# A change to a kernel

A Trainium2 kernel in Tile for eight cores. Each change is traced through the code before it is run; then its result is given, and at the end why.

## The inputs

From the reference program:

~~~python
D_MODEL = 1024
BATCH = 1
SEQ = 512
DEPTH = 1
CHUNK = 64
MIX_WIDTH = D_MODEL
A_HEADS = 8
A_KV_HEADS = 2
A_HEAD_DIM = 64
A_WIDTH = A_HEADS * A_HEAD_DIM
WINDOW = 128
WINDOW_CHUNKS = max(1, round(WINDOW / CHUNK))
B_HEADS = 4
B_KEY_DIM = 128
B_VAL_DIM = 128
B_WIDTH = B_HEADS * B_VAL_DIM
ROPE_BASE = 10000.0
GN_EPS = 1e-5
REL_BUCKETS = 32
REL_MAX_DIST = 128
N_GROUPS = 4
EXPERTS_PER_GROUP = 4
N_EXPERTS = N_GROUPS * EXPERTS_PER_GROUP
TOP_K_IN_GROUP = 2
D_EXPERT = 512
RMS_EPS = 1e-6
IN_SPLITS = [A_WIDTH, A_KV_HEADS * A_HEAD_DIM, A_KV_HEADS * A_HEAD_DIM,
             B_HEADS * B_KEY_DIM, B_HEADS * B_KEY_DIM, B_WIDTH, B_WIDTH]
IN_COLS = sum(IN_SPLITS)
kernel_name = "hymba_swa_sink_retention_hier_moe"
_drawn_inputs = setup_float32
def setup_float32(seed: int = 0) -> dict:
    key = jax.random.key(0)
    ks = jax.random.split(key, 17)
    f = jnp.float32
    nrm = lambda k, shape, s: jax.random.normal(k, shape, f) * s
    return {
        "x": nrm(ks[0], (BATCH, SEQ, D_MODEL), 1.0),
        "norm1_g": 1.0 + nrm(ks[1], (DEPTH, D_MODEL), 0.01),
        "w_in": nrm(ks[2], (DEPTH, D_MODEL, IN_COLS), D_MODEL ** -0.5),
        "attn_sinks": nrm(ks[3], (DEPTH, A_HEADS), 0.5),
        "rel_bias": nrm(ks[4], (REL_BUCKETS, A_HEADS), 0.5),
        "ret_gn_g": 1.0 + nrm(ks[5], (DEPTH, B_WIDTH), 0.01),
        "w_out": nrm(ks[6], (DEPTH, MIX_WIDTH, D_MODEL), MIX_WIDTH ** -0.5),
        "norm2_g": 1.0 + nrm(ks[7], (DEPTH, D_MODEL), 0.01),
        "router_group_w": nrm(ks[8], (DEPTH, D_MODEL, N_GROUPS), D_MODEL ** -0.5),
        "router_group_b": nrm(ks[9], (DEPTH, N_GROUPS), 0.01),
        "router_expert_w": nrm(ks[10], (DEPTH, D_MODEL, N_EXPERTS), D_MODEL ** -0.5),
        "router_expert_b": nrm(ks[11], (DEPTH, N_EXPERTS), 0.01),
        "w_gate": nrm(ks[12], (DEPTH, N_EXPERTS, D_MODEL, D_EXPERT), D_MODEL ** -0.5),
        "w_up": nrm(ks[13], (DEPTH, N_EXPERTS, D_MODEL, D_EXPERT), D_MODEL ** -0.5),
        "w_down": nrm(ks[14], (DEPTH, N_EXPERTS, D_EXPERT, D_MODEL), D_EXPERT ** -0.5),
        "final_norm_g": 1.0 + nrm(ks[15], (D_MODEL,), 0.01),
    }
def setup_float32(seed=0):
    import zlib
    import numpy as np
    out = dict(_drawn_inputs(seed))
    spreads = {}
    factors = {'norm1_g': 3.044,
     'attn_sinks': 64.0,
     'ret_gn_g': 5.344,
     'norm2_g': 4.455,
     'router_group_b': 36.768,
     'router_expert_b': 16.765,
     'final_norm_g': 32.846}
    for name, (base, spread) in spreads.items():
        noise = np.random.default_rng([zlib.crc32(name.encode()), seed]).standard_normal(out[name].shape)
        drawn = base * np.exp(spread * noise) if base else spread * noise
        out[name] = __import__('jax').numpy.asarray(drawn.astype(out[name].dtype))
    for name, factor in factors.items():
        out[name] = (out[name] * factor).astype(out[name].dtype)
    return out
def setup_inputs():
    return {k: jnp.asarray(v).astype(jnp.bfloat16) for k, v in setup_float32(0).items()}
~~~

## The kernel

This version passes the check below. Lines that stand in the diff are not repeated here, as marked.

~~~python
import math
import numpy as np
from concourse import mybir
import concourse.bass as bass
F32 = mybir.dt.float32
BF = mybir.dt.bfloat16
I32 = mybir.dt.int32
ALU = mybir.AluOpType
ACT = mybir.ActivationFunctionType
AX = mybir.AxisListType
CORES = ("core_a", "core_b", "hbm")
CAP = 96
G8 = [list(range(8))]
def input_shard_spec():
    return {
        "w_gate": (None, CORES, None, None),
        "w_up": (None, CORES, None, None),
        "w_down": (None, CORES, None, None),
    }
def _bucket(rel):
    n = np.abs(rel)
    large = 8 + (
        np.log(np.maximum(n, 1).astype(np.float32) / np.float32(8))
        / np.float32(math.log(16))
        * np.float32(8)
    ).astype(np.int32)
    large = np.minimum(large, 15)
    return np.where(rel > 0, 16, 0) + np.where(n < 8, n, large)
def _tables():
    import ml_dtypes
    bf = ml_dtypes.bfloat16
    t = {}
    inv = (10000.0 ** (-np.arange(64, dtype=np.float32) / np.float32(64))).astype(np.float32)
    ang = (np.arange(512, dtype=np.float32)[:, None] * inv[None]).astype(np.float32)
    cos, sin = np.cos(ang.astype(np.float64)), np.sin(ang.astype(np.float64))
    cos2 = np.concatenate([cos, cos], axis=1)
    sin2 = np.concatenate([-sin, sin], axis=1)
    m = np.arange(128)[:, None]
    n = np.arange(128)[None, :]
    loc = np.arange(256.0)[:, None]
    rot = np.zeros((8, 128, 2, 2, 256), np.float32)
    dec = np.zeros((4, 128, 128), np.float32)
    col = np.zeros((8, 128, 2), np.float32)
    for c in range(8):
        h, half = c // 2, c % 2
        g = 1.0 - 2.0 ** (-5.0 - h)
        rows = slice(256 * half, 256 * half + 256)
        both = np.concatenate([cos2[rows], sin2[rows]], axis=1)
        kq = np.stack([both * g ** (255.0 - loc), both * g ** (loc + 1.0) * 128.0**-0.5], axis=1)
        rot[c] = kq.reshape(2, 128, 2, 256).transpose(1, 0, 2, 3)
        ok = (m // 64) <= (n // 64)
        dec[h] = np.where(ok, g ** (2.0 * np.maximum(m - n, 0) - 256.0), 0.0)
        col[c, :, 0] = half
        col[c, :, 1] = g**-256.0
    t["rot"] = rot
    t["dec"] = dec
    t["col"] = col
    rel = np.arange(-191, 128)
    t["onehot"] = (np.arange(32)[:, None] == _bucket(rel)[None, :]).astype(bf)
    q = 127 - np.arange(128)[:, None]
    cc = np.arange(192)[None, :]
    jw = cc - 64 * (q // 64)
    amask = np.zeros((2, 128, 2, 192), np.float32)
    amask[:] = np.where((jw >= 0) & (jw < 128), 0.0, -1e30)[None, :, None, :]
    amask[0, :, 0, 0:64] = -1e30
    t["amask"] = amask.astype(bf)
    p = np.arange(128)
    c32 = np.zeros((128, 256), np.float32)
    c32[:, 0:128] = np.eye(128)
    c32[:, 128:192] = p[:, None] % 64 == np.arange(64)[None, :]
    c32[:, 192:256] = 1.0
    t["c32"] = c32
    t["ij"] = np.concatenate([np.eye(128), np.eye(128)[::-1]], axis=1).astype(bf)
    cb = np.zeros((128, 4 * 128 + 256), np.float32)
    cb[:, 128:256] = p[:, None] < p[None, :]
    cb[:, 256:384] = 1.0
    cb[:, 384:512] = p[None, :]
    for a in range(4):
        for b in range(16):
            cb[np.arange(8) * 16 + b, 512 + a * 64 + a * 16 + b] = 1.0
    t["cb"] = cb.astype(bf)
    return t
def kernel(tc, ins, outs):
# ... lines 84 to 90 stand in the diff
    V, S, P, PE = nc.vector, nc.scalar, nc.gpsimd, nc.tensor
    from contextlib import ExitStack
    with ExitStack() as es:
        cp = es.enter_context(tc.sbuf_pool(name="cp", bufs=1))
        wp = es.enter_context(tc.sbuf_pool(name="wp", bufs=2))
        def T1(shape, dt, name, tag=None):
            return cp.tile(shape, dt, name=name, tag=tag or name)
        half = pid % 2
        duo = pid // 2
        ij = T1([128, 256], BF, "ij")
# ... lines 101 to 113 stand in the diff
        def load_win(src, dst, n):
            nc.sync.dma_start(out=win[:, :, dst : dst + n], in_=wv[:, :, bass.ds(src, n)])
        load_win(1280 + 128 * duo, 0, 128)
        load_win(1792 + 128 * duo, 128, 128)
        rot = T1([128, 2, 2, 256], F32, "rot")
        nc.sync.dma_start(out=rot[:], in_=T["rot"][bass.ds(pid, 1)].rearrange("o p t g c -> (o p) t g c"))
        c32 = T1([128, 256], F32, "c32")
        nc.sync.dma_start(out=c32[:], in_=T["c32"][:, :])
        load_win(768 + 128 * duo, 256, 128)
        load_win(128 * duo, 384, 128)
        load_win(512 + 64 * (pid // 4), 512, 64)
        load_win(640 + 64 * (pid // 4), 576, 64)
        load_win(2304 + 128 * duo, 640, 128)
        amask = T1([128, 2, 192], BF, "amask")
        P.dma_start(out=amask[:], in_=T["amask"][bass.ds(half, 1)].rearrange("o p t c -> (o p) t c"))
        col = T1([128, 2], F32, "col")
        P.dma_start(out=col[:], in_=T["col"][bass.ds(pid, 1)].rearrange("o p c -> (o p) c"))
        sinkb = T1([128, 2], BF, "sinkb")
        P.dma_start(out=sinkb[:], in_=ins["attn_sinks"][0:1, bass.ds(2 * duo, 2)].partition_broadcast(128))
        dec = T1([128, 128], F32, "dec")
        P.dma_start(out=dec[:], in_=T["dec"][bass.ds(duo, 1)].rearrange("o m n -> (o m) n"))
        gnb = T1([128, 128], BF, "gnb")
        P.dma_start(out=gnb[:], in_=ins["ret_gn_g"][0:1, bass.ds(128 * duo, 128)].partition_broadcast(128))
        identb = ij[:, 0:128]
        ident = c32[:, 0:128]
        mhalf = T1([128, 4], F32, "mhalf")
        V.memset(mhalf[:], -0.5)
        def rsqrt(o, i, eps):
            V.tensor_scalar(o, i, eps, None, ALU.add)
            P.tensor_tensor(o, o, mhalf[0 : o.shape[0], 0 : o.shape[1]], ALU.pow)
        fp_ctx = tc.psum_pool(name="fp", bufs=5)
        fp = fp_ctx.__enter__()
        pj_ctx = tc.psum_pool(name="pjp", bufs=3)
# ... lines 147 to 152 stand in the diff
        xl = T1([128, 8, 320], BF, "xl", "s2")
        ssq = T1([128, 3], F32, "ssq")
        rs1 = T1([128, 3], F32, "rs1")
# ... lines 156 to 171 stand in the diff
            PE.transpose(tp[:, 64:192], xt[:, 1, ks_], identb)
            PE.transpose(tp[:, 0:64], xt[0:64, 0, ks_], identb[0:64, 0:64])
            PE.transpose(tp[:, 192:320], xt[:, 2, ks_], identb)
            S.activation(xh[:, k, :], tp[:], ACT.Copy, scale=g1[:, k : k + 1])
            V.scalar_tensor_tensor(xl[:, k, :], tp[:], g1[:, k : k + 1], xh[:, k, :], ALU.mult, ALU.subtract)
        junk = wp.tile([128, 1024], BF, name="junk")
        S.activation(junk[:], xt[:, 2, :], ACT.Square, accum_out=ssq[:, 2:3])
        rsqrt(rs1[:, 2:3], ssq[:, 2:3], 1024e-6)
        junk = wp.tile([128, 1024], BF, name="junk")
        S.activation(junk[0:64], xt[0:64, 0, :], ACT.Square, accum_out=ssq[0:64, 0:1])
        rsqrt(rs1[0:64, 0:1], ssq[0:64, 0:1], 1024e-6)
        nsink = T1([128, 2], F32, "nsink")
        P.tensor_scalar(nsink[:], sinkb[:], -1.0, None, ALU.mult)
        gn = T1([128, 128], F32, "gn")
        P.tensor_scalar(gn[:], gnb[:], 0.5, None, ALU.mult)
        snd = T1([128, 2, 256], F32, "snd")
        vt = T1([128, 2, 128], F32, "vt")
        rk = T1([128, 2, 128], F32, "rk")
        rq = T1([128, 2, 128], F32, "rq")
        qT = T1([128, 2, 128], F32, "qT")
        kT = T1([128, 2, 128], F32, "kT")
        pa = T1([128, 3, 256], F32, "pa")
        aqT = T1([128, 256], F32, "aqT")
        akT = T1([128, 320], F32, "akT")
        va = T1([128, 3, 64], F32, "va")
        toks = (slice(0, 64), slice(64, 192), slice(192, 320))
        def proj(i, c0, c1, name):
            m = 64 if i == 0 else 128
            pj = pjp.tile([128, 512], F32, name=name, tag="pj")
            for k in range(8):
                for n, src in enumerate((xh, xl)):
                    PE.matmul(
                        pj[0:m, 0 : c1 - c0], lhsT=src[:, k, toks[i]], rhs=win[:, k, c0:c1],
                        start=k == 0 and n == 0, stop=k == 7 and n == 1,
                    )
            return pj
        def rotate(dst, src, r, tab):
            ta = wp.tile([128, 128], F32, name="ta")
            tb = wp.tile([128, 128], F32, name="tb")
            V.scalar_tensor_tensor(ta[:], src, r, tab[:, 0:128], ALU.mult, ALU.mult)
            V.scalar_tensor_tensor(tb[:, 0:64], src[:, 64:128], r, tab[:, 128:192], ALU.mult, ALU.mult)
            V.scalar_tensor_tensor(tb[:, 64:128], src[:, 0:64], r, tab[:, 192:256], ALU.mult, ALU.mult)
            V.tensor_tensor(dst, ta[:], tb[:], ALU.add)
        for t in range(2):
            pj = proj(t + 1, 0, 256, "pj1")
            r = rs1[:, t + 1 : t + 2]
            S.activation(vt[:, t, :], pj[:, 128:256], ACT.Copy, scale=r)
            rotate(rk[:, t, :], pj[:, 0:128], r, rot[:, t, 0, :])
        lst = PS([128, 2, 128], "lst")
        for t in range(2):
# ... lines 222 to 227 stand in the diff
        with tc.collective(replica_groups=G8, shared_outs=[rall[:]], sems=1) as cc:
            inc = cc.remote_dma_broadcast_einops(rall[:], lsum[:], remote_sem=cc.sems[0], repeat="R p f -> S p R f")
# ... lines 230 to 237 stand in the diff
            PE.transpose(tt[0:m, 0:n], src, ident[0:n, 0:n])
            if eng is S:
                S.copy(dst, tt[0:m, 0:n])
            else:
                V.tensor_copy(dst, tt[0:m, 0:n])
        sms, pts, os_, sts = [], [], [], []
        pj = proj(0, 512, 640, "pjh")
        S.activation(pa[0:64, 0, 128:192], pj[0:64, 0:64], ACT.Copy, scale=rs1[0:64, 0:1])
        S.copy(pa[0:64, 0, 192:256], pa[0:64, 0, 128:192])
        S.activation(va[0:64, 0, :], pj[0:64, 64:128], ACT.Copy, scale=rs1[0:64, 0:1])
        to_T(akT[:, 0:64], pa[0:64, 0, 128:256], S)
        for t in range(2):
            pj = proj(t + 1, 256, 576, "pj2")
            r = rs1[:, t + 1 : t + 2]
            S.activation(pa[:, t + 1, 0:192], pj[:, 128:320], ACT.Copy, scale=r)
            S.copy(pa[:, t + 1, 192:256], pa[:, t + 1, 128:192])
            rotate(rq[:, t, :], pj[:, 0:128], r, rot[:, t, 1, :])
            c = slice(128 * t, 128 * t + 128)
            to_T(aqT[:, c], pa[:, t + 1, 0:128], S)
            to_T(akT[:, 64 + 128 * t : 192 + 128 * t], pa[:, t + 1, 128:256], S)
            sa = [PS([128, 192], f"sa{h}") for h in range(2)]
            for h in range(2):
                PE.matmul(sa[h][:], lhsT=ij[:, 128:256], rhs=hm[:, t, h], start=True, stop=False)
            for h in range(2):
                hp_ = slice(64 * h, 64 * h + 64)
                PE.matmul(sa[h][:], lhsT=aqT[hp_, c], rhs=akT[hp_, 128 * t : 128 * t + 192], start=False, stop=True)
            pt_ = T1([128, 2, 256], F32, f"pt{t}")
            if t:
                P.memset(pt_[:, :, 0:64], 0.0)
            sm = T1([128, 16], F32, f"sm{t}")
            for h in range(2):
                V.tensor_reduce(sm[:, h : h + 1], sa[h][:], AX.X, ALU.max)
            V.scalar_tensor_tensor(sm[:, 2:4], sm[:, 0:2], -0.125, nsink[:], ALU.mult, ALU.min)
            for h in range(2):
                S.activation(pt_[:, h, 64:256], sa[h][:], ACT.Exp, bias=sm[:, 2 + h : 3 + h], scale=0.125, accum_out=sm[:, 4 + h : 5 + h])
            V.tensor_tensor(sm[:, 6:8], sm[:, 2:4], nsink[:], ALU.subtract)
            S.activation(sm[:, 8:10], sm[:, 6:8], ACT.Exp)
            V.tensor_tensor(sm[:, 10:12], sm[:, 4:6], sm[:, 8:10], ALU.add)
            V.reciprocal(sm[:, 12:14], sm[:, 10:12])
            sms.append(sm)
            to_T(kT[:, t, :], rk[:, t, :], V)
            to_T(qT[:, t, :], rq[:, t, :], S)
            sp_ = PS([128, 128], "sps")
            PE.matmul(sp_[:], lhsT=kT[:, t, :], rhs=qT[:, t, :], start=True, stop=True)
            sd = T1([128, 128], F32, f"sd{t}")
            V.tensor_tensor(sd[:], sp_[:], dec[:], ALU.mult)
            k0 = 64 if t == 0 else 0
            kk = 128 - k0
            pT = PS([128, 2, 2, 128], "pT")
            for h in range(2):
                PE.transpose(pT[0:kk, 0, h, :], pt_[:, h, k0:128], ident)
                PE.transpose(pT[:, 1, h, :], pt_[:, h, 128:256], ident)
            pTs = T1([128, 2, 2, 128], F32, f"pTs{t}")
            S.copy(pTs[0:kk, 0], pT[0:kk, 0])
            V.tensor_copy(pTs[:, 1], pT[:, 1])
            pts.append(pTs)
            o_ps = PS([128, 128], "ops")
            PE.matmul(o_ps[:], lhsT=sd[:], rhs=vt[:, t, :], start=True, stop=False)
            PE.matmul(o_ps[:], lhsT=qT[:, t, :], rhs=rr[:, t, :], start=False, stop=True)
            o_sb = T1([128, 128], F32, f"o{t}")
            V.tensor_copy(o_sb[:], o_ps[:])
            st = T1([128, 12], F32, f"st{t}")
            V.bn_stats(st[:, 0:6], o_ps[:])
            V.bn_aggr(st[:, 6:8], st[:, 0:6])
            rsqrt(st[:, 8:9], st[:, 7:8], 1e-5)
            os_.append(o_sb)
            sts.append(st)
# ... lines 305 to 313 stand in the diff
                PE.matmul(ya[:, h, :], lhsT=pts[t][0:kk, 0, h, :], rhs=va[0:kk, t, :], start=True, stop=False)
                PE.matmul(ya[:, h, :], lhsT=pts[t][:, 1, h, :], rhs=va[:, t + 1, :], start=False, stop=True)
            th = wp.tile([128, 128], F32, name="th")
            S.activation(th[:], gt[:], ACT.Tanh, scale=0.5)
            V.scalar_tensor_tensor(th[:], th[:], 1.0, gt[:], ALU.add, ALU.mult)
            gr = wp.tile([128, 128], F32, name="gr")
            V.scalar_tensor_tensor(gr[:], gn[:], sts[t][:, 8:9], th[:], ALU.mult, ALU.mult)
            V.scalar_tensor_tensor(snd[:, t, 128:256], os_[t][:], sts[t][:, 6:7], gr[:], ALU.subtract, ALU.mult)
            for h in range(2):
                S.activation(snd[:, t, 64 * h : 64 * h + 64], ya[:, h, :], ACT.Copy, scale=sms[t][:, 12 + h : 13 + h])
        pj_ctx.__exit__(None, None, None)
        fp_ctx.__exit__(None, None, None)
        ps = es.enter_context(tc.psum_pool(name="ps", bufs=4, reuse_waits="tile"))
        pb = es.enter_context(tc.psum_pool(name="pb", bufs=2, reuse_waits="tile"))
        rcv = T1([128, 2, 256], F32, "rcv")
        with tc.collective(replica_groups=G8, shared_outs=[rcv[:]], sems=2) as cc:
            for t in range(2):
                inc = cc.remote_dma_broadcast_einops(
                    rcv[:, t], snd[:, t], remote_sem=cc.sems[t], rearrange="R (S b) f -> S (R b) f", sizes={"b": 16}
                )
            trig_mix = cc.last_trigger.ins.name
            for t in range(2):
                cc.wait_inc(cc.sems[t], inc, acquire=[rcv[:, t]])
        late = []
        def later(out, in_):
            late.append(nc.sync.dma_start(out=out, in_=in_))
        wo = T1([128, 8, 1024], BF, "wo")
        wov = ins["w_out"][0].rearrange("(k p) d -> p k d", p=128)
        for k in range(0, 8, 2):
            later(wo[:, k : k + 2], wov[:, k : k + 2])
        xo = T1([64, 1024], BF, "xo")
        for t in range(2):
            for hf in range(2):
                p0 = 32 * t + 16 * hf
                P.dma_start(out=xo[p0 : p0 + 16, :], in_=x[bass.ds(256 * hf + 128 * t + 16 * pid, 16), :])
        g2b = T1([128, 8], BF, "g2b")
        P.dma_start(out=g2b[:], in_=ins["norm2_g"][0].rearrange("(k p) -> p k", p=128))
        rwb = T1([128, 8, 20], BF, "rwb")
        P.dma_start(out=rwb[:, :, 0:4], in_=ins["router_group_w"][0].rearrange("(k p) e -> p k e", p=128))
        P.dma_start(out=rwb[:, :, 4:20], in_=ins["router_expert_w"][0].rearrange("(k p) e -> p k e", p=128))
        rbb = T1([64, 20], BF, "rbb")
        P.dma_start(out=rbb[:, 0:4], in_=ins["router_group_b"][0:1, :].partition_broadcast(64))
        P.dma_start(out=rbb[:, 4:20], in_=ins["router_expert_b"][0:1, :].partition_broadcast(64))
        cb = T1([128, 768], BF, "cb")
        P.dma_start(out=cb[:], in_=T["cb"][:, :])
        gfb = T1([64, 1024], BF, "gfb")
        P.dma_start(out=gfb[:], in_=ins["final_norm_g"].rearrange("(o d) -> o d", o=1).partition_broadcast(64))
        wg = T1([128, 2, 8, 512], BF, "wg")
        wu = T1([128, 2, 8, 512], BF, "wu")
        wd = T1([128, 2, 4, 1024], BF, "wd")
        for e in range(2):
            for w, src, n in ((wg, "w_gate", 4), (wu, "w_up", 4), (wd, "w_down", 2)):
                v = ins[src][0, e].rearrange("(k p) f -> p k f", p=128)
                for q in range(2):
                    later(w[:, e, n * q : n * q + n], v[:, n * q : n * q + n])
        g2 = T1([128, 8], F32, "g2")
        P.tensor_scalar(g2[:], g2b[:], 32.0, None, ALU.mult)
        rw = T1([128, 8, 20], F32, "rw")
# ... lines 372 to 379 stand in the diff
            for _ in range(n):
                if dep.dtype == F32:
                    PE.matmul(w[0:m, 0:256], lhsT=dep, rhs=c32[0:kk, 0:256], start=True, stop=True)
                else:
                    PE.matmul(w[0:m, :], lhsT=dep, rhs=wo[0:kk, 0, 0:512], start=True, stop=True)
        warm(snd[:, 1, 0:64], 4)
        mm = T1([128, 8, 2, 64], BF, "mm")
        for t in range(2):
            mT = ps.tile([128, 2, 128], F32, name="mT", tag="a")
            for b in range(2):
                PE.transpose(mT[:, b, :], rcv[:, t, 128 * b : 128 * b + 128], ident)
# ... lines 391 to 430 stand in the diff
        P.memset(pay2[:], 0.0)
        ag = tc.collective(replica_groups=G8, shared_outs=[al[:], al2[:]], sems=2)
        cc = ag.__enter__()
        inc0 = cc.remote_dma_broadcast_einops(
            al[:], pay[:], remote_sem=cc.sems[0], repeat="R (a b) c -> S (R b) a c", sizes={"b": 16}
# ... lines 436 to 442 stand in the diff
        V.tensor_scalar(pen[:], lg[:, 0:4], rt[:, 2:3], -1e30, ALU.is_lt, ALU.mult)
        em = T1([64, 16], F32, "em")
        V.tensor_tensor(
            em[:].rearrange("p (g e) -> p g e", g=4), lg[:, 4:20].rearrange("p (g e) -> p g e", g=4),
            pen[:].unsqueeze(2).to_broadcast([64, 4, 4]), ALU.add,
        )
        v8 = T1([64, 8], F32, "v8")
        V.max(v8[:], em[:])
        V.tensor_scalar(rt[:, 5:6], v8[:, 0:1], -1.0, None, ALU.mult)
        ex = T1([64, 16], F32, "ex")
        S.activation(ex[:], em[:], ACT.Exp, bias=rt[:, 5:6])
        V.tensor_scalar(rt[:, 3:4], rt[:, 2:3], -1.0, None, ALU.mult)
        eg = T1([64, 4], F32, "eg")
        S.activation(eg[:], lg[:, 0:4], ACT.Exp, bias=rt[:, 3:4], accum_out=rt[:, 4:5])
        exm = T1([64, 16], F32, "exm")
        V.scalar_tensor_tensor(exm[:], em[:], v8[:, 1:2], ex[:], ALU.is_ge, ALU.mult, accum_out=rt[:, 6:7])
        V.tensor_tensor(rt[:, 7:8], rt[:, 6:7], rt[:, 4:5], ALU.mult)
        V.reciprocal(rt[:, 8:9], rt[:, 7:8])
        V.tensor_scalar(pay2[:, 0:16], exm[:], rt[:, 8:9], None, ALU.mult)
        inc1 = cc.remote_dma_broadcast_einops(
            al2[:], pay2[:], remote_sem=cc.sems[1], repeat="R (a b) c -> S (R b) a c", sizes={"b": 16}
        )
        cc.wait_inc(cc.sems[0], inc0, acquire=[al[:]])
        cc.wait_inc(cc.sems[1], inc1, acquire=[al2[:]])
        ag.__exit__(None, None, None)
        for i, d in enumerate(late):
            dep = trig_state if i < 7 else trig_mix if i < 12 else trig_x1
            tc.add_manual_dep(
# ... lines 471 to 476 stand in the diff
        mk = T1([128, 4, 2], BF, "mk")
        V.tensor_scalar(mk[:], cw[:], 0.0, None, ALU.is_gt)
        pos_ps = ps.tile([128, 4, 2], F32, name="posps", tag="a")
        PE.matmul(pos_ps[:], lhsT=cb[:, 128:256], rhs=mk[:], start=True, stop=False)
        for s in range(3):
            n = 3 - s
            PE.matmul(
                pos_ps[:, s + 1 : 4, :], lhsT=cb[:, 256:384], rhs=mk[:, s : s + 1, :].to_broadcast([128, n, 2]), start=False, stop=s == 2
            )
        pm = T1([128, 4, 2], F32, "pm")
# ... lines 487 to 498 stand in the diff
            else:
                pmb = pm
            for e in range(2):
                for s in range(4):
                    V.tensor_scalar(sel[:, s, e, :], cb[:, 384 : 384 + C], pmb[:, s, e : e + 1], al2[:, s, 16:17], ALU.is_equal, ALU.mult)
            for e in range(2):
                for s in range(4):
                    P.tensor_scalar(selw[:, s, e, :], cb[:, 384 : 384 + C], pmb[:, s, e : e + 1], cw[:, s, e : e + 1], ALU.is_equal, ALU.mult)
            acs = []
            for e in range(2):
                for q in range(2):
                    hp = ps.tile([128, 4, C], F32, name="hp", tag="a")
                    for i in range(4):
                        d = 4 * q + i
                        for s in range(4):
                            PE.matmul(
                                hp[:, i, :], lhsT=al[:, s, 128 * d : 128 * d + 128], rhs=sel[:, s, e, :], start=s == 0, stop=s == 3
                            )
                    if q:
                        V.tensor_copy(hg[:, e, 4:8, :], hp[:])
                    else:
                        S.copy(hg[:, e, 0:4, :], hp[:])
                gu = pb.tile([128, 2, 4, 128], F32, name="gu", tag="pj")
                for f in range(4):
                    for i, w in enumerate((wg, wu)):
                        for k in range(8):
                            PE.matmul(
                                gu[:, i, f, 0:C], lhsT=w[:, e, k, 128 * f : 128 * f + 128], rhs=hg[:, e, k, :],
                                start=k == 0, stop=k == 7,
                            )
                sg = pool.tile([128, 4, C], BF, name=f"sg{e}")
                S.activation(sg[:], gu[:, 0, :, 0:C], ACT.Silu)
                ac = pool.tile([128, 4, C], BF, name=f"ac{e}")
                V.tensor_tensor(ac[:], gu[:, 1, :, 0:C], sg[:], ALU.mult)
                acs.append(ac)
            scp = ps.tile([C, 2, 4, 128], BF, name="scp", tag="a")
            for e in range(2):
# ... lines 536 to 541 stand in the diff
                    PE.matmul(
                        yps[e][:, h, :], lhsT=acs[e][:, f, :], rhs=wd[:, e, f, 512 * h : 512 * h + 512], start=f == 0, stop=f == 3
                    )
                if e:
                    V.tensor_copy(ys[:, e, h], yps[e][:, h, :])
                else:
                    S.copy(ys[:, e, h], yps[e][:, h, :])
            down(0, 0)
            down(0, 1)
# ... lines 551 to 578 stand in the diff
                inc = cc.remote_dma_broadcast_einops(
                    yr[:, h], Y[:, h], remote_sem=cc.sems[h], rearrange="R (S b) a c -> S (R b) a c", sizes={"b": 16}
                )
            for h in range(2):
                cc.wait_inc(cc.sems[h], inc, acquire=[yr[:, h]])
# ... lines 584 to 612 stand in the diff
~~~

## The check

Each version is built for the chip and then run in the instruction-level simulator with its race detector on. The run must end, and the outputs must be finite and agree with the reference within bounds. A version can fail by a data race, a semaphore race, a deadlock, NaN or inf, wrong values, a read of memory that it has not written, or a refusal by the build. The simulator fills memory that was never written with NaN and refuses most reads of bytes that still belong to an earlier tile. Tile gives a tile its slot at its first write; tiles of one tag take their slots in the order in which the code first writes them, while other ready work may be reordered; a deadlock over slots is found when the kernel is built.

## Change 1, to the kernel above

~~~diff
--- before.py
+++ after.py
@@ -84,7 +84,7 @@
     nc = tc.nc
     pid = nc.partition_id()
     T = {k: nc.inline_tensor(v, name="tab_" + k) for k, v in _tables().items()}
-    scr = nc.dram_tensor("bias_scratch", [2 * 319], BF, kind="Internal")
+    scr = nc.dram_tensor("bias_scratch", [8 * 319], BF, kind="Internal")
     x = ins["x"][0]
     w_in = ins["w_in"][0]
     out = outs[0][0]
@@ -101,13 +101,13 @@
         xt = T1([128, 3, 1024], BF, "xt", "s0")
         g1b = T1([128, 8], BF, "g1b")
         oh = T1([32, 319], BF, "oh")
-        rb = T1([32, 2], BF, "rb")
+        rb = T1([32, 8], BF, "rb")
         nc.sync.dma_start(out=xt[:, 1, :], in_=x[bass.ds(256 * half, 128), :])
         nc.sync.dma_start(out=xt[0:64, 0, :], in_=x[bass.ds(192 * half, 64), :])
         nc.scalar.dma_start(out=ij[:], in_=T["ij"][:, :])
+        nc.scalar.dma_start(out=oh[:], in_=T["onehot"][:, :])
+        nc.scalar.dma_start(out=rb[:], in_=ins["rel_bias"][:, :])
         nc.scalar.dma_start(out=g1b[:], in_=ins["norm1_g"][0].rearrange("(k p) -> p k", p=128))
-        P.dma_start(out=oh[:], in_=T["onehot"][:, :])
-        P.dma_start(out=rb[:], in_=ins["rel_bias"][:, bass.ds(2 * duo, 2)])
         nc.sync.dma_start(out=xt[:, 2, :], in_=x[bass.ds(256 * half + 128, 128), :])
         win = T1([128, 8, 768], BF, "win", "s3")
         wv = w_in.rearrange("(k p) c -> p k c", p=128)
@@ -147,6 +147,20 @@
         pjp = pj_ctx.__enter__()
         def PS(shape, name, dt=F32):
             return fp.tile(shape, dt, name=name, tag="a")
+        wps = PS([128, 256], "wps")
+        for _ in range(12):
+            PE.matmul(wps[:], lhsT=identb, rhs=ij[:], start=True, stop=True)
+        fps = PS([8, 319], "fps")
+        PE.matmul(fps[:], lhsT=rb[:], rhs=oh[:], start=True, stop=True)
+        fsb = T1([8, 319], BF, "fsb")
+        S.activation(fsb[:], fps[:], ACT.Copy, scale=8.0)
+        P.dma_start(out=scr[:].rearrange("(q c) -> q c", c=319), in_=fsb[:])
+        hankel = bass.AP(scr, 0, [[638, 4], [1, 128], [319, 2], [1, 192]])
+        hk = T1([128, 2, 192], BF, "hk")
+        P.dma_start(out=hk[:], in_=hankel[bass.ds(duo, 1)].rearrange("o p h c -> (o p) h c"))
+        hm = T1([128, 2, 2, 192], BF, "hm")
+        for t in range(2):
+            P.tensor_tensor(hm[:, t], hk[:], amask[:, t, :].unsqueeze(1).to_broadcast([128, 2, 192]), ALU.add)
         g1 = T1([128, 8], F32, "g1")
         V.tensor_scalar(g1[:], g1b[:], 32.0, None, ALU.mult)
         xh = T1([128, 8, 320], BF, "xh", "s1")
@@ -156,16 +170,6 @@
         junk = wp.tile([128, 1024], BF, name="junk")
         V.scalar_tensor_tensor(junk[:], xt[:, 1, :], 1.0, xt[:, 1, :], ALU.mult, ALU.mult, accum_out=ssq[:, 1:2])
         rsqrt(rs1[:, 1:2], ssq[:, 1:2], 1024e-6)
-        fps = PS([2, 319], "fps")
-        PE.matmul(fps[:], lhsT=rb[:], rhs=oh[:], start=True, stop=True)
-        fsb = T1([2, 319], BF, "fsb")
-        V.tensor_scalar(fsb[:], fps[:], 8.0, None, ALU.mult)
-        P.dma_start(out=scr[:].rearrange("(q c) -> q c", c=319), in_=fsb[:])
-        hk = T1([128, 2, 192], BF, "hk")
-        P.dma_start(out=hk[:], in_=bass.AP(scr, 0, [[1, 128], [319, 2], [1, 192]]))
-        hm = T1([128, 2, 2, 192], BF, "hm")
-        for t in range(2):
-            P.tensor_tensor(hm[:, t], hk[:], amask[:, t, :].unsqueeze(1).to_broadcast([128, 2, 192]), ALU.add)
         for k in range(8):
             tp = PS([128, 320], "tp", BF)
             ks_ = slice(128 * k, 128 * k + 128)
@@ -222,6 +226,8 @@
             PE.matmul(lst[:, t, :], lhsT=rk[:, t, :], rhs=vt[:, t, :], start=True, stop=True)
         l0 = T1([128, 128], F32, "l0")
         S.copy(l0[:], lst[:, 0, :])
+        l0g = T1([128, 128], F32, "l0g")
+        S.activation(l0g[:], lst[:, 0, :], ACT.Copy, scale=col[:, 1:2])
         lsum = T1([128, 128], F32, "lsum")
         V.tensor_tensor(lsum[:], lst[:, 1, :], l0[:], ALU.add)
         rall = T1([128, 8, 128], F32, "rall", "s4")
@@ -230,8 +236,8 @@
             trig_state = cc.last_trigger.ins.name
             cc.wait_inc(cc.sems[0], inc, acquire=[rall[:]])
         rr = T1([128, 2, 128], F32, "rr")
-        V.tensor_scalar(rr[:, 0, :], rall[:, bass.ds(2 * duo, 1), :].rearrange("p o f -> p (o f)"), col[:, 0:1], None, ALU.mult)
-        V.scalar_tensor_tensor(rr[:, 1, :], l0[:], col[:, 1:2], rr[:, 0, :], ALU.mult, ALU.add)
+        P.tensor_scalar(rr[:, 0, :], rall[:, bass.ds(2 * duo, 1), :].rearrange("p o f -> p (o f)"), col[:, 0:1], None, ALU.mult)
+        P.tensor_tensor(rr[:, 1, :], l0g[:], rr[:, 0, :], ALU.add)
         def to_T(dst, src, eng):
             tt = PS([128, 128], "tt")
             n, m = src.shape
@@ -305,9 +311,9 @@
         for t in range(2):
             pj = proj(t + 1, 576, 768, "pj3")
             r = rs1[:, t + 1 : t + 2]
-            S.activation(va[:, t + 1, :], pj[:, 0:64], ACT.Copy, scale=r)
             gt = wp.tile([128, 128], F32, name="gt")
             S.activation(gt[:], pj[:, 64:192], ACT.Copy, scale=r)
+            V.tensor_scalar(va[:, t + 1, :], pj[:, 0:64], r, None, ALU.mult)
             ya = PS([128, 2, 64], "ya")
             kk = 64 if t == 0 else 128
             for h in range(2):
@@ -372,8 +378,6 @@
         P.tensor_tensor(rw[:], rwb[:], g2[:].unsqueeze(2).to_broadcast([128, 8, 20]), ALU.mult)
         rbias = T1([64, 20], F32, "rbias")
         P.tensor_copy(rbias[:], rbb[:])
-        gf = T1([64, 1024], F32, "gf")
-        P.tensor_scalar(gf[:], gfb[:], 32.0, None, ALU.mult)
         def warm(dep, n):
             w = ps.tile([128, 512], F32, name="warm", tag="a")
             m, kk = dep.shape[1], dep.shape[0]
@@ -391,40 +395,38 @@
             src = mT[:].rearrange("p b (j c) -> p (b j) c", c=32)
             S.copy(mm[:, :, 0, 32 * t : 32 * t + 32], src)
             V.tensor_tensor(mm[:, :, 1, 32 * t : 32 * t + 32], src, mm[:, :, 0, 32 * t : 32 * t + 32], ALU.subtract)
-        x1s = T1([128, 1024], F32, "x1s")
+        warm(mm[:, 0, 0, 0:32], 3)
         x1T = T1([128, 8, 64], F32, "x1T")
         x1g = T1([128, 8, 64], BF, "x1g")
-        sq = T1([128, 8, 64], F32, "sq")
-        for hf in range(2):
-            hs = slice(512 * hf, 512 * hf + 512)
-            xs_ps = ps.tile([128, 512], F32, name="xsp", tag="a")
-            for kk in range(8):
-                PE.matmul(xs_ps[:], lhsT=mm[:, kk].rearrange("p l t -> p (l t)"), rhs=wo[:, kk, hs], start=kk == 0, stop=kk == 7)
-            S.copy(x1s[:, 512 * hf : 512 * hf + 256], xs_ps[:, 0:256])
-            V.tensor_copy(x1s[:, 512 * hf + 256 : 512 * hf + 512], xs_ps[:, 256:512])
+        sq = T1([128, 8, 64], BF, "sq")
+        xlo = T1([128, 8, 64], F32, "xlo")
         for hf in range(2):
             ds_ = slice(4 * hf, 4 * hf + 4)
-            x1p = ps.tile([128, 4, 64], F32, name="x1p", tag="a")
+            x1p = ps.tile([128, 4, 2, 64], F32, name="x1p", tag="a")
             for dd in range(4):
-                d = 4 * hf + dd
-                PE.matmul(x1p[:, dd, :], lhsT=xo[:, 128 * d : 128 * d + 128], rhs=identb[0:64, 0:64], start=True, stop=False)
-                PE.matmul(x1p[:, dd, :], lhsT=x1s[:, 128 * d : 128 * d + 128], rhs=c32[:, 128:192], start=False, stop=True)
-            V.tensor_copy(x1T[:, ds_], x1p[:])
-            S.activation(sq[:, ds_], x1p[:], ACT.Square)
-            V.tensor_tensor(x1g[:, ds_], x1p[:], g2[:, ds_].unsqueeze(2).to_broadcast([128, 4, 64]), ALU.mult)
-        lg_ps = ps.tile([64, 32], F32, name="lgps", tag="a")
-        for d in range(8):
-            PE.matmul(lg_ps[:, 20:21], lhsT=sq[:, d, :], rhs=c32[:, 192:193], start=d == 0, stop=d == 7)
-        for d in range(8):
-            PE.matmul(lg_ps[:, 0:20], lhsT=x1T[:, d, :], rhs=rw[:, d, :], start=d == 0, stop=d == 7)
+                c = slice(128 * (4 * hf + dd), 128 * (4 * hf + dd) + 128)
+                for kk in range(8):
+                    PE.matmul(x1p[:, dd], lhsT=wo[:, kk, c], rhs=mm[:, kk], start=kk == 0, stop=False)
+                PE.matmul(x1p[:, dd, 0], lhsT=xo[:, c], rhs=identb[0:64, 0:64], start=False, stop=True)
+            S.copy(xlo[:, ds_], x1p[:, :, 1])
+            V.tensor_tensor(x1T[:, ds_], x1p[:, :, 0], xlo[:, ds_], ALU.add)
+            S.activation(sq[:, ds_], x1T[:, ds_], ACT.Square)
+            V.tensor_tensor(x1g[:, ds_], x1T[:, ds_], g2[:, ds_].unsqueeze(2).to_broadcast([128, 4, 64]), ALU.mult)
+        lg_ps = ps.tile([64, 20], F32, name="lgps", tag="a")
+        ss_ps = ps.tile([64, 1], F32, name="ssps", tag="a")
+        ptp = pb.tile([64, 1024], BF, name="ptp", tag="pj")
+        for hf in range(2):
+            for d in range(4 * hf, 4 * hf + 4):
+                PE.matmul(lg_ps[:], lhsT=x1T[:, d, :], rhs=rw[:, d, :], start=d == 0, stop=d == 7)
+            for d in range(4 * hf, 4 * hf + 4):
+                PE.transpose(ptp[:, 128 * d : 128 * d + 128], x1g[:, d, :], identb)
+            for d in range(4 * hf, 4 * hf + 4):
+                PE.matmul(ss_ps[:], lhsT=sq[:, d, :], rhs=cb[:, 256:257], start=d == 0, stop=d == 7)
         rt = T1([64, 16], F32, "rt")
-        rsqrt(rt[:, 1:2], lg_ps[:, 20:21], 1024e-6)
-        ptp = ps.tile([64, 1024], BF, name="ptp", tag="a")
-        for d in range(8):
-            PE.transpose(ptp[:, 128 * d : 128 * d + 128], x1g[:, d, :], identb)
         pay = T1([64, 1024], BF, "pay")
         S.copy(pay[:, 0:512], ptp[:, 0:512])
         V.tensor_copy(pay[:, 512:1024], ptp[:, 512:1024])
+        rsqrt(rt[:, 1:2], ss_ps[:], 1024e-6)
         al = T1([128, 4, 1024], BF, "al", "s2")
         al2 = T1([128, 4, 20], F32, "al2")
         pay2 = T1([64, 20], F32, "pay2")
@@ -436,7 +438,7 @@
         )
         trig_x1 = cc.last_trigger.ins.name
         lg = T1([64, 20], F32, "lg")
-        V.scalar_tensor_tensor(lg[:], lg_ps[:, 0:20], rt[:, 1:2], rbias[:], ALU.mult, ALU.add)
+        V.scalar_tensor_tensor(lg[:], lg_ps[:], rt[:, 1:2], rbias[:], ALU.mult, ALU.add)
         P.tensor_copy(pay2[:, 16:17], rt[:, 1:2])
         V.tensor_reduce(rt[:, 2:3], lg[:, 0:4], AX.X, ALU.max)
         pen = T1([64, 4], F32, "pen")
@@ -471,6 +473,13 @@
                 d.ins, dep, mybir.DependencyInfo(mybir.DependencyClass.Sync, mybir.DependencyReason.DATA), reason="load after the exchange"
             )
         S.activation(rt[:, 9:10], ex[:, 0:1], ACT.Silu)
+        x1t = pb.tile([64, 1024], F32, name="x1t", tag="pj")
+        for d in range(8):
+            PE.transpose(x1t[:, 128 * d : 128 * d + 128], x1T[:, d, :], ident)
+        x1b = T1([64, 1024], BF, "x1b")
+        S.copy(x1b[:], x1t[:])
+        gf = T1([64, 1024], F32, "gf")
+        S.activation(gf[:], gfb[:], ACT.Copy, scale=32.0)
         warm(pay[:, 896:1024], 10)
         cw = T1([128, 4, 2], F32, "cw")
         V.tensor_copy(cw[:], al2[:, :, bass.ds(2 * pid, 2)])
@@ -487,12 +496,18 @@
         V.tensor_scalar(pm[:], mk[:], -4096.0, 4096.0, ALU.mult, ALU.add)
         V.tensor_tensor(pm[:], pm[:], pos_ps[:], ALU.add)
         Y = T1([128, 2, 4, 512], BF, "Y", "s0")
-        def moe(base, C, pool, first):
+        Yov = T1([128, 2, 4, 512], BF, "Yov")
+        P.memset(Yov[:], 0.0)
+        cnt_ps = ps.tile([128, 2], F32, name="cntps", tag="a")
+        for s in range(4):
+            PE.matmul(cnt_ps[:], lhsT=cb[:, 256:384], rhs=mk[:, s, :], start=s == 0, stop=s == 3)
+        cnt = T1([128, 1], I32, "cnt")
+        V.tensor_reduce(cnt[:], cnt_ps[:], AX.X, ALU.max)
+        def hidden(base, C, pool):
             sel = pool.tile([128, 4, 2, C], BF, name="sel")
             selw = pool.tile([128, 4, 2, C], BF, name="selw")
             hg = pool.tile([128, 2, 8, C], BF, name="hg")
             sc = pool.tile([C, 2, 4, 128], BF, name="sc")
-            ys = pool.tile([C, 2, 2, 512], BF, name="ys")
             if base:
                 pmb = pool.tile([128, 4, 2], F32, name="pmb")
                 V.tensor_scalar(pmb[:], pm[:], float(-base), None, ALU.add)
@@ -536,6 +551,9 @@
                 for s in range(4):
                     PE.transpose(scp[:, e, s, :], selw[:, s, e, :], identb)
             V.tensor_copy(sc[:], scp[:])
+            return acs, sc
+        def scatter(acs, sc, C, pool, dst):
+            ys = pool.tile([C, 2, 2, 512], BF, name="ys")
             yps = [pb.tile([C, 2, 512], F32, name="yp", tag="pj") for e in range(2)]
             def down(e, h):
                 for f in range(4):
@@ -551,28 +569,26 @@
             for h in range(2):
                 down(1, h)
                 for s in range(4):
+                    act = s == 1
                     yo = ps.tile([128, 512], F32, name="yo", tag="a")
                     for e in range(2):
-                        PE.matmul(yo[:], lhsT=sc[:, e, s, :], rhs=ys[:, e, h], start=e == 0, stop=e == 1)
-                    if not first:
-                        V.tensor_tensor(Y[:, h, s], yo[:], Y[:, h, s], ALU.add)
-                    elif s % 2:
-                        S.copy(Y[:, h, s], yo[:])
+                        PE.matmul(yo[:], lhsT=sc[:, e, s, :], rhs=ys[:, e, h], start=e == 0, stop=e == 1 and not act)
+                    if act:
+                        PE.matmul(yo[:], lhsT=identb, rhs=Yov[:, h, s], start=False, stop=True)
+                        S.copy(dst[:, h, s], yo[:])
                     else:
-                        V.tensor_copy(Y[:, h, s], yo[:])
+                        V.tensor_tensor(dst[:, h, s], yo[:], Yov[:, h, s], ALU.add)
         mp = es.enter_context(tc.sbuf_pool(name="mp", bufs=1))
-        cnt_ps = ps.tile([128, 2], F32, name="cntps", tag="a")
-        for s in range(4):
-            PE.matmul(cnt_ps[:], lhsT=cb[:, 256:384], rhs=mk[:, s, :], start=s == 0, stop=s == 3)
-        cnt = T1([128, 1], I32, "cnt")
-        V.tensor_reduce(cnt[:], cnt_ps[:], AX.X, ALU.max)
-        moe(0, CAP, mp, True)
+        acs, sc = hidden(0, CAP, mp)
         nmax = nc.values_load(cnt[0:1, 0:1], min_val=0, max_val=512)
         with tc.If(nmax > CAP):
-            b = CAP
-            while b < 512:
-                moe(b, min(128, 512 - b), mp, False)
-                b += 128
+            with tc.sbuf_pool(name="mo", bufs=1) as mo:
+                b = CAP
+                while b < 512:
+                    C = min(128, 512 - b)
+                    scatter(*hidden(b, C, mo), C, mo, Yov)
+                    b += 128
+        scatter(acs, sc, CAP, mp, Y)
         yr = T1([128, 2, 4, 512], BF, "yr", "s1")
         with tc.collective(replica_groups=G8, shared_outs=[yr[:]], sems=2) as cc:
             for h in range(2):
@@ -584,29 +600,38 @@
         fr = T1([64, 4], F32, "fr")
         ob = T1([64, 2, 512], BF, "ob")
         oa = T1([128, 2, 4, 512], BF, "oa", "s3")
+        of = T1([128, 2, 4, 512], BF, "of", "s0")
+        rf = T1([128, 4], F32, "rf")
         junk3 = T1([64, 1024], F32, "junk3", "s4")
         zp = pb.tile([64, 2, 512], F32, name="zp", tag="pj")
         for h in range(2):
-            for dd in range(4):
-                PE.matmul(zp[:, h, 128 * dd : 128 * dd + 128], lhsT=x1T[:, 4 * h + dd, :], rhs=ident, start=dd == 0, stop=False)
+            PE.matmul(zp[:, h, :], lhsT=identb[0:64, 0:64], rhs=x1b[:, 512 * h : 512 * h + 512], start=True, stop=False)
         warm(Y[:, 1, 3, 0:128], 4)
+        ag = tc.collective(replica_groups=G8, shared_outs=[oa[:], rf[:]], sems=3)
+        cc = ag.__enter__()
         for h in range(2):
             for a in range(4):
                 PE.matmul(zp[:, h, :], lhsT=cb[:, 512 + 64 * a : 576 + 64 * a], rhs=yr[:, h, a, :], start=False, stop=a == 3)
             S.activation(junk3[:, 512 * h : 512 * h + 512], zp[:, h, :], ACT.Square, accum_out=fr[:, h : h + 1])
+            V.tensor_tensor(ob[:, h], zp[:, h, :], gf[:, 512 * h : 512 * h + 512], ALU.mult)
+            inc = cc.remote_dma_broadcast_einops(
+                oa[:, h], ob[:, h], remote_sem=cc.sems[h], repeat="R (a b) c -> S (R b) a c", sizes={"b": 16}
+            )
         V.scalar_tensor_tensor(fr[:, 2:3], fr[:, 0:1], 1024e-6, fr[:, 1:2], ALU.add, ALU.add)
         P.tensor_tensor(fr[:, 3:4], fr[:, 2:3], mhalf[0:64, 0:1], ALU.pow)
+        incr = cc.remote_dma_broadcast_einops(
+            rf[:], fr[:, 3:4], remote_sem=cc.sems[2], repeat="R (a b) c -> S (R b) (a c)", sizes={"b": 16}
+        )
         for h in range(2):
-            V.scalar_tensor_tensor(ob[:, h], zp[:, h, :], fr[:, 3:4], gf[:, 512 * h : 512 * h + 512], ALU.mult, ALU.mult)
-        with tc.collective(replica_groups=G8, shared_outs=[oa[:]], sems=2) as cc:
-            for h in range(2):
-                inc = cc.remote_dma_broadcast_einops(
-                    oa[:, h], ob[:, h], remote_sem=cc.sems[h], repeat="R (a b) c -> S (R b) a c", sizes={"b": 16}
-                )
-            for h in range(2):
-                cc.wait_inc(cc.sems[h], inc, acquire=[oa[:, h]])
+            cc.wait_inc(cc.sems[h], inc, acquire=[oa[:, h]])
+        cc.wait_inc(cc.sems[2], incr, acquire=[rf[:]])
+        ag.__exit__(None, None, None)
         ov = out.rearrange("(u t p) d -> p t u d", p=128, u=2)
         for h in range(2):
             for t in range(2):
-                eng = nc.sync if t else nc.scalar
-                eng.dma_start(out=ov[:, t, :, 512 * h : 512 * h + 512], in_=oa[:, h, 2 * t : 2 * t + 2])
+                for a in (2 * t, 2 * t + 1):
+                    if h and t == 0:
+                        S.activation(of[:, h, a], oa[:, h, a], ACT.Copy, scale=rf[:, a : a + 1])
+                    else:
+                        V.tensor_scalar(of[:, h, a], oa[:, h, a], rf[:, a : a + 1], None, ALU.mult)
+                nc.sync.dma_start(out=ov[:, t, :, 512 * h : 512 * h + 512], in_=of[:, h, 2 * t : 2 * t + 2])
~~~

### Trace

1. The diff in order, facts only.
- `scr` grows to 8*319. `rb` becomes [32,8]; `oh` and `rb` load on the scalar queue.
- The bias block moves ahead of `g1`: `wps` and `fps` [8,319] in fp tag "a", `fsb`, `hankel` with `bass.ds(duo, 1)`, `hk`, `hm`. The old block goes.
- `l0g` is new; both `rr` writes go to gpsimd. `va[:, t + 1]` goes to vector.
- `gf` moves after the gather. `x1s` goes; `x1p` becomes [128,4,2,64]. `xlo` is new, `sq` is BF, `ss_ps` is new, and `ptp` moves to pb tag "pj".
- `x1t` (pb) and `x1b` are new. `Yov` is new, and `cnt` is computed earlier.
- `moe` splits into `hidden` and `scatter`, with pool `mo` inside the If.
- `of` takes tag "s0", `rf` is new, and the last gather has `sems=3`.

2. Does the Hankel read stay inside `scr`? The largest element is 638*3 + 127 + 319 + 191 = 2551, and the size is 2552. For duo=0 rows 0 and 1 are read, and for duo=3 rows 6 and 7, the same heads as the old `ins["rel_bias"][:, bass.ds(2 * duo, 2)]`. `fsb` [8,319] fills all 2552 before the read, on the same DRAM tensor. The `(o p)` merge is over o of count 1. In bounds, and written first.

3. Are `wps` and `fps` legal? `wps` is 256 fp32 columns and `fps` 319, each below 512. `ij` is loaded before, and `oh` and `rb` are both BF with 32 contraction rows. Scale 8.0 moves from vector to `ACT.Copy`, with the same value. fp has five slots; `wps` has no reader, and its release depends on its matmuls alone.

4. Does gpsimd touch PSUM in `rr`? `rall`, `col`, `l0g` and `rr` are SBUF; `l0g` is written from `lst` by scalar. rr[:,1] = l0*col1 + rr[:,0], as before. The `rall` read follows `cc.wait_inc(cc.sems[0], inc, acquire=[rall[:]])`. No illegal operand. `va` is vector reading one PSUM input with scalar `r`, which is legal.

5. Do accumulation bits break in `x1p`? A tile is 4*2*64 = 512 fp32, one bank. For dd=0, kk=0 clears the bank's bits and writes columns 0–127; kk=1..7 add; `xo` adds on 0–63, whose bits are set. dd=1 then clears the bits again, but the Trainium skill's PSUM page says data stays, and dd=0 is never added to later. dd=3 ends the same way. The hi and lo halves are joined by `xlo`, with one PSUM input in `V.tensor_tensor(x1T[:, ds_], x1p[:, :, 0], xlo[:, ds_], ALU.add)`. The result equals the old `c32[:, 128:192]` fold.

6. Do the interleaved `lg_ps`, `ptp` and `ss_ps` groups clear one another? They are three live tiles, hence three banks: two in ps, one in pb. `ss_ps` uses ones from `cb[:, 256:257]`. In `lg_ps` and `ss_ps` starts occur only at d=0. No bits are shared. pb takes 2 slots of 4096 bytes (4 banks) and ps takes 4, eight in all. `x1t` [64,1024] F32 is 4096 bytes, and each transpose of 128 columns stays in a bank.

7. Is the overflow path right? `Yov` is zeroed by gpsimd before the If; each trip adds into it; the final `scatter` adds it through vector or, for s=1, through `identb` in the matmul. `acs` and `sc` live in `mp`, while the If's tiles live in `mo`, so no tag of `mp` is refilled while `acs` and `sc` are live. For pb, `gu` is fully read before the If. No slot cycle shows.

8. The final norm: `rf[:, a]` holds rows R*16+b, column a, from "R (a b) c -> S (R b) (a c)"; `oa` has the same (R b), a order. Each `of` read follows three waits. `of` replaces `Y` in s0: `Y` is read by its sends and by `warm(Y[:, 1, 3, 0:128], 4)`, both earlier. Arrival of `oa` from all peers also follows their receipt of this core's `Y` data. `x1b` in bf16 adds one rounding.

9. Does SBUF hold it? `mp` no longer serves all sizes: `mp` stays open (through `es`) while `mo` is open, and cp grows by `Yov`. Bytes per partition in cp, one slot per tag:
- `ij` through `mhalf`, with s0 8192 and s3 12288: 28346.
- `fsb`, `hk`, `hm`, `g1`, s1 8192, s2 8192, `ssq`, `rs1`: 19382, total 47728.
- `nsink` through `va`: 13832, total 61560.
- `l0`, `l0g`, `lsum`, s4 4096, `rr`: 6656, total 68216.
- `pt`, `sm`, `sd`, `pTs`, `o`, `st`: 10464, total 78680.
- `rcv`, `wo` 16384, `xo`, router tables, `cb`, `gfb`, `wg`+`wu`+`wd` 49152, `rw`, `rbias`: 74344, total 153024.
- `mm` through `exm`: 11040, total 164064.
- `x1b` 2048, `gf` 4096, `Yov` 8192, small ones 84: total 178484.
- `fr`, `ob`, `rf`: 2080, total 180564.

10. The other pools. wp: (2048 + 5*512)*2 = 9216, total 189780. `mp` at C=96: `sel` 1536, `selw` 1536, `hg` 3072, `sc` 2048, `ys` 4096, `sg` 1536, `ac` 1536 = 15360, total 205140. `mo` opens with b=96, C=128: 2048+2048+4096+2048+4096+2048+2048+32 = 18464, total 223604. The Trainium skill's SBUF page gives 224 KiB active less 16 KiB of descriptor scratch, about 208 KiB = 212992. The total is 10612 bytes over.

11. Does the old kernel fit by the same count? cp was 172856 (with `x1s` 4096 and `sq` 2048, without `Yov`, `xlo`, `x1b`, `l0g`, `rf`), wp 9216, and `mp` at C=128 18464: 200536, below 212992. So the count agrees with the passing version. Could pools overlap? cp, wp and `mp` are all entered in `es` and remain open during the If; tags share only within a pool, so no printed line lets `mo` lie over them. The scratch cannot be taken as unused either, since many `P.dma_start` lines use the software rings.

12. Weighing: arithmetic, bits, semaphores and slot order close. The space excess would be met first, at build, on every schedule. The doubt left is whether the 16 KiB scratch is really withheld; against the bare 224 KiB (229376) the total would fit. The forecast is a refusal for lack of SBUF when `mo` is placed.

Verdict before the run: the build refuses it (chance of passing: 40 in 100).

### Result

The version was refused by the build.

~~~text
ValueError: Not enough space for pool "mo" with 18.03125 kb per partition, max_allocated=0 in MemoryType.SB. There was 7.125 kb per partition left
Pool allocated at kernel.py:661
~~~

## Trying a fix

Step 10 found it: `mo`, 18464 bytes, is the message's 18.03125 kb, opened while `cp`, `wp` and `mp` stay; 7.125 kb, 7296 bytes, remained. The missing 11168 bytes come from dead slots: `Yov` takes `win`'s, `gf` takes `rot`'s, freeing 8192 + 4096 = 12288.

~~~diff
--- before.py
+++ after.py
@@ -479,5 +479,5 @@
         x1b = T1([64, 1024], BF, "x1b")
         S.copy(x1b[:], x1t[:])
-        gf = T1([64, 1024], F32, "gf")
+        gf = T1([64, 1024], F32, "gf", "rot")
         S.activation(gf[:], gfb[:], ACT.Copy, scale=32.0)
         warm(pay[:, 896:1024], 10)
@@ -497,5 +497,5 @@
         V.tensor_tensor(pm[:], pm[:], pos_ps[:], ALU.add)
         Y = T1([128, 2, 4, 512], BF, "Y", "s0")
-        Yov = T1([128, 2, 4, 512], BF, "Yov")
+        Yov = T1([128, 2, 4, 512], BF, "Yov", "s3")
         P.memset(Yov[:], 0.0)
         cnt_ps = ps.tile([128, 2], F32, name="cntps", tag="a")
~~~

The space left becomes 19584 bytes against the 18464 of `mo`, a margin of 1120. Neither shared slot grows. `win` and `rot` are last read in the projections, before `Yov` and `gf` are written, and `oa` follows `Yov` only after the final `scatter`. The remaining risk is a fault behind the refusal, such as `of` replacing `Y` while its sends are being tracked, or a rounding bound. A pass is likely. Chance of passing: 81 in 100.

The patched version passed the check.

The run confirms that the pools now fit and that nothing else behind the refusal fails the check; it was not made on a chip. It does not test either shared slot alone. The patch cures the fault for the check: the bytes are reused after their last readers. It gives up some freedom: the memset of `Yov` waits for the reads of `win`, and `oa` waits for the final `scatter`.

## Why change 1 failed

The rule is that pools open together need separate space: a tag shares slots only inside its own pool, and the sum must fit in what the Trainium skill's SBUF page leaves after the 16 KiB scratch, about 208 KiB. Before the change `moe` was called with `mp` for all sizes, so tiles of one name shared a slot sized for the largest one, and no second scratch pool was opened. By the unpadded counts `cp` also grew by 7708 bytes (172856 to 180564), which is part of the 11168 missing. The split alone would already be too much: 172856 + 9216 + 15360 + 18464 = 215896, above 212992.

On a chip. The build refuses this version, so no program exists and nothing reaches a chip.

The trace in hindsight. The forecast was right. Step 10 decided it: its figure for `mo` equals the message's.

Step 10 is false in "10612 bytes over": the message gives 11168. Its "total 205140" should be 205536, which is 396 more. The count used unpadded sizes, and the padding of small tiles likely makes up at least part of that.

Step 8 is false in "Each `of` read follows three waits": a read of `oa[:, h]` and `rf` depends on two counts, `sems[h]` and `sems[2]`.

Step 9's running totals and step 11's 200536 also use unpadded sizes. A similar shortfall would still leave step 11's sum below 212992, as the passing build bears out. Step 12's doubt whether the scratch is "really withheld" is settled: against 229376 bytes `mo` would have fitted.

To carry over. When a change splits one scratch pool into two that are open together, add up every pool that is open at that point. Count for each tag its largest tile, padded to 32 bytes per partition, times its `bufs`, and compare the sum with the space left after the DMA scratch.
